# A change to a kernel

A Trainium2 kernel in Tile. Each change is traced through the code before it is run; then its result is given, and at the end why.

## The inputs

From the reference program:

~~~python
D_MODEL = 1024
BATCH = 1
SEQ = 1024
DEPTH = 1
MIX_WIDTH = D_MODEL
ATTN_WIDTH = MIX_WIDTH // 2
ATTN_HEADS = 8
ATTN_HEAD_DIM = ATTN_WIDTH // ATTN_HEADS
DILATED_PATTERNS = ((128, 1), (512, 4), (2048, 16))
ATTN_BLOCK = 128
ATTN_PAD_UNIT = ATTN_BLOCK * 16
HGRN_WIDTH = MIX_WIDTH - ATTN_WIDTH
HGRN_EXPAND = 128
HGRN_HEADS = HGRN_WIDTH // HGRN_EXPAND
HGRN_FDIM = HGRN_EXPAND
HGRN_IDIM = HGRN_WIDTH // HGRN_HEADS
HGRN_CHUNK = 64
D_FF = 2816
CONV_WIDTH = 3
NORM_EPS = 1e-6
IN_SIZES = (ATTN_WIDTH, ATTN_WIDTH, ATTN_WIDTH, HGRN_WIDTH, HGRN_WIDTH, HGRN_WIDTH, HGRN_WIDTH)
IN_TOTAL = sum(IN_SIZES)
IN_SPLITS = [sum(IN_SIZES[:j + 1]) for j in range(len(IN_SIZES) - 1)]
kernel_name = 'hybrid_dilated_attn_hgrn2_convglu'
_drawn_inputs = setup_inputs
def setup_inputs(seed: int = 0) -> dict:
    key = jax.random.key(seed)
    ks = jax.random.split(key, 13)
    f32 = jnp.float32
    nrm = lambda k, shape: jax.random.normal(k, shape, f32)
    return {
        'x': nrm(ks[0], (BATCH, SEQ, D_MODEL)),
        'norm1_g': 1.0 + 0.02 * nrm(ks[1], (DEPTH, D_MODEL)),
        'w_in': nrm(ks[2], (DEPTH, D_MODEL, IN_TOTAL)) * D_MODEL ** -0.5,
        'attn_norm_g': 1.0 + 0.02 * nrm(ks[3], (DEPTH, ATTN_WIDTH)),
        'hgrn_norm_g': 1.0 + 0.02 * nrm(ks[4], (DEPTH, HGRN_WIDTH)),
        'hgrn_lb_logits': 0.1 * nrm(ks[5], (DEPTH + 1, HGRN_WIDTH)),
        'w_out': nrm(ks[6], (DEPTH, MIX_WIDTH, D_MODEL)) * MIX_WIDTH ** -0.5,
        'norm2_g': 1.0 + 0.02 * nrm(ks[7], (DEPTH, D_MODEL)),
        'w_up': nrm(ks[8], (DEPTH, D_MODEL, 2 * D_FF)) * D_MODEL ** -0.5,
        'conv_w': nrm(ks[9], (DEPTH, CONV_WIDTH, D_FF)) * CONV_WIDTH ** -0.5,
        'conv_b': 0.02 * nrm(ks[10], (DEPTH, D_FF)),
        'w_down': nrm(ks[11], (DEPTH, D_FF, D_MODEL)) * D_FF ** -0.5,
        'final_norm_g': 1.0 + 0.02 * nrm(ks[12], (D_MODEL,)),
    }
def setup_inputs(seed=0):
    import zlib
    import numpy as np
    out = dict(_drawn_inputs(seed))
    spreads = {}
    factors = {'attn_norm_g': 4.947,
     'hgrn_norm_g': 8.0,
     'hgrn_lb_logits': 8.0,
     'norm2_g': 4.371,
     'conv_b': 6.374,
     'final_norm_g': 2.895}
    for name, (base, spread) in spreads.items():
        noise = np.random.default_rng([zlib.crc32(name.encode()), seed]).standard_normal(out[name].shape)
        drawn = base * np.exp(spread * noise) if base else spread * noise
        out[name] = __import__('jax').numpy.asarray(drawn.astype(out[name].dtype))
    for name, factor in factors.items():
        out[name] = (out[name] * factor).astype(out[name].dtype)
    return out
~~~

## The kernel

This version passes the check below. Parts that the changes do not touch are left out, as marked.

~~~python
import math
from contextlib import ExitStack
import concourse.bass as bass
import concourse.tile as tile
from concourse import mybir
from concourse._compat import with_exitstack
from concourse.masks import make_identity
F32 = mybir.dt.float32
F32R = mybir.dt.float32r
I32 = mybir.dt.int32
AF = mybir.ActivationFunctionType
ALU = mybir.AluOpType
PSUM = bass.MemoryType.PSUM
P = 128
SEQ = 1024
DM = 1024
NCT = DM // P
H2 = 512
NH = 8
DH = 64
NG = 4
NFF = 22
EPS = 1e-6
KS = 3
GB = 3
BIG = 1e30
V_G1 = 0
V_AG = 8
V_HG = 12
V_LB = 16
V_G2 = 24
V_CW = 32
V_CB = V_CW + 3 * NFF
V_GF = V_CB + NFF
V_N = V_GF + 8
def f32(ap):
    return ap.bitcast(F32)
class Ring:
    RAWS, DEPTH = 5, 5
    def __init__(self, nc, pool, plan):
        self.nc, self.pool = nc, pool
        self.plan, self.at, self.live, self.n = list(plan), 0, {}, 0
        self.raws = 0
        self.aside = {}
    def raw(self, src=None):
        t = self.pool.tile([P, H2], F32, tag="raw", name=f"raw{self.raws}", bufs=self.RAWS)
        self.raws += 1
        if src is not None:
            t = t[:, : src.shape[-1]]
            self.nc.sync.dma_start(t, src)
        return t
    def fill(self, count=99):
        while count and self.at < len(self.plan):
            key, src = self.plan[self.at]
            other = key in self.aside
            if (other and self.aside[key] is None) or (not other and self.n == self.DEPTH):
                return
            count -= 1
            i = self.at
            self.at += 1
            raw = src(self) if callable(src) else self.raw(src)
            w = raw.shape[-1]
            if other:
                hi, lo = self.aside[key](i)
            else:
                self.n += 1
                hi = self.pool.tile([P, H2], F32R, tag="whi", name=f"whi{i}", bufs=self.DEPTH)
                lo = self.pool.tile([P, H2], F32R, tag="wlo", name=f"wlo{i}", bufs=self.DEPTH)
            self.nc.scalar.copy(hi[:, :w], raw)
            self.nc.gpsimd.tensor_sub(lo[:, :w], raw, f32(hi[:, :w]))
            self.live[key] = (hi, lo)
    def get(self, key):
        return self.live[key]
    def done(self, key):
        del self.live[key]
        self.n -= key not in self.aside
        self.fill()
class Mix:
    def __init__(self, nc, w):
        self.nc, self.w = nc, w
    def part(self, i):
        return self.w[:, KS * P * i : KS * P * (i + 1)]
    def a11(self, ring):
        self.g0, self.v0, self.v1 = (ring.raw(self.part(i)) for i in range(3))
        return self.g0
    def s1(self, ring):
        self.s = ring.raw()[:, : KS * P]
        self.nc.vector.tensor_add(self.s, self.v0, self.v1)
        self.nc.vector.tensor_sub(self.v0, self.g0, self.v0)
        return self.s
    def s2(self, ring):
        self.nc.vector.tensor_sub(self.s, self.s, self.g0)
        return self.s
    def a12(self, ring):
        self.g1 = ring.raw(self.part(3))
        return self.g1
    def s3(self, ring):
        return self.v0
    def s4(self, ring):
        self.nc.vector.tensor_sub(self.s, self.g1, self.s)
        return self.s
    def a22(self, ring):
        return self.v1
class Fill:
    def __init__(self):
        self.q, self.credit = [], 0.0
    def add(self, *gens):
        self.q += gens
    def run(self, us=1e9):
        self.credit += us
        while self.q and self.credit > 0:
            c = next(self.q[0], None)
            if c is None:
                self.q.pop(0)
            else:
                self.credit -= c
        if us > 1e6:
            self.credit = 0.0
@with_exitstack
def hybrid_kernel(ctx: ExitStack, tc: tile.TileContext, xT, w_qk, w_tok, w_hg, w_out, w_up,
                  w_down, vecs, amask, hmask, out):
    nc = tc.nc
    PE, DVE, ACT, POOL = nc.tensor, nc.vector, nc.scalar, nc.gpsimd
    ctx.enter_context(tc.manual_schedule(engines={mybir.EngineType.PE}))
    def pool(name, side, **kw):
        return tc.tile_pool(name=name, bufs=1, side=side, reuse_waits="tile", **kw)
# ... lines 127 to 129 left out
    vec = cpool.tile([P, V_N], F32, name="vec")
    ident = cpool.tile([P, P], F32, name="ident")
    ones = cpool.tile([P, P], F32, name="ones")
    lb = cpool.tile([P, 2 * NG], F32, name="lb")
    epst = cpool.tile([P, 1], F32, name="epst")
    R1T = cpool.tile([P, 8], F32, name="R1T")
# ... lines 136 to 139 left out
    plan = []
    def want(key, src):
        plan.append(((key, 0), src[:, 0:H2]))
        plan.append(((key, 1), src[:, H2 : 2 * H2]))
    def want_tok(key, g):
        for i in range(4):
            plan.append(((key, i), w_tok[g, i // 2, :, (i % 2) * H2 : (i % 2 + 1) * H2]))
    def want_hg(kind, h):
        want((kind, h), w_hg[4 * {"hq": 0, "hf": 1, "hg": 2}[kind] + h])
# ... lines 149 to 169 left out
    for hf in range(2):
        for d in range(0, NCT, 2):
            for part in range(2):
                for e in (d, d + 1):
                    plan.append(((("out", hf, e), part), w_out[e, :, part * H2 : (part + 1) * H2]))
    def want_down(fs):
        for i in range(2):
            for f in fs:
                plan.append(((("dn", f), i), w_down[f, :, i * H2 : (i + 1) * H2]))
    def part(f, i):
        return w_up[f, :, KS * P * i : KS * P * i + (KS * P if i < 4 else H2)]
    for f in range(NFF):
        if f < 2:
            plan += [((x, f), part(f, i)) for x, i in (("a11", 0), ("a12", 3), ("pl", 4), ("a21", 1), ("a22", 2))]
        else:
            m = Mix(nc, w_up[f])
            plan += [((x, f), getattr(m, x)) for x in ("a11", "a12", "s1", "s2")]
            plan += [(("pl", f), part(f, 4))] + [((x, f), getattr(m, x)) for x in ("s4", "s3", "a22")]
        if f >= 2 and f % 2 == 0:
            want_down((f - 2, f - 1))
    want_down((NFF - 2, NFF - 1))
    ring = Ring(nc, ringp, plan)
    def col(j):
        return vec[:, j : j + 1]
    def rstd(y, ms, t, ss, inv):
        ACT.activation(t, ss, AF.Ln, bias=epst, scale=inv)
        ACT.activation(y, t, AF.Exp, scale=-0.5)
        DVE.tensor_scalar(ms, ss, inv, EPS, op0=ALU.mult, op1=ALU.add)
        DVE.tensor_mul(t, y, y)
        DVE.scalar_tensor_tensor(ms, t, -0.5, ms, op0=ALU.mult, op1=ALU.mult)
        DVE.scalar_tensor_tensor(y, ms, 1.5, y, op0=ALU.add, op1=ALU.mult)
        return y
    rv_cm = pool("rv", "right")
    rv = rv_cm.__enter__()
    def rtile(name, dt=F32):
        return rv.tile([P, H2], dt, tag="r", name=name, bufs=8)
    def vtile(shape, dt, name):
        return rv.tile(shape, dt, tag="v", name=name, bufs=2)
    u_cm = pool("u", "left")
    up_ = u_cm.__enter__()
    uhi = up_.tile([P, NCT, SEQ], F32R, name="uhi")
    ulo = up_.tile([P, NCT, SEQ], F32R, name="ulo")
    R1 = up_.tile([P, SEQ], F32, name="R1")
    ps1_cm = pool("ps1", "left", space=PSUM)
    ps1 = ps1_cm.__enter__()
    def bank(tag, name):
        return ps1.tile([P, H2], F32, tag=tag, name=name, bufs=2)
    at_cm = pool("at", "right")
    at = at_cm.__enter__()
    TB = 3
    def aside(i):
        return tuple(at.tile([P, H2], F32R, tag=x, name=f"{x}w{i}", bufs=TB) for x in ("th", "tl"))
    ring.aside = {(("qk", 1), i): aside for i in range(2)}
    early = [(x, 1) for x in ("a11", "a12", "pl")]
    for key in early:
        ring.aside[key] = None
    nc.sync.dma_start(vec, vecs)
    xts = {}
    for hf in range(2):
        xts[hf] = vtile([P, NCT, H2], F32, f"xt{hf}")
        for c in range(NCT):
            nc.sync.dma_start(xts[hf][:, c], xT[c, :, halves[hf]])
            if hf == 0 and c in (0, 3):
                ring.fill(2)
    ring.fill()
    sums = {}
    def scale_x(hf, c):
        t = halves[hf]
        x = xts[hf][:, c]
        ACT.mul(uhi[:, c, t], x, col(V_G1 + c))
        DVE.scalar_tensor_tensor(ulo[:, c, t], x, col(V_G1 + c), f32(uhi[:, c, t]), op0=ALU.mult, op1=ALU.subtract)
    def square_x(hf, c):
        x = xts[hf][:, c]
        if c == 0:
            sums[hf] = rtile(f"sums{hf}")
            ACT.activation(sums[hf], x, AF.Square)
        else:
            sq = rtile(f"sq{hf}_{c}")
            ACT.activation(sq, x, AF.Square)
            (POOL if c in (2, 4) else DVE).tensor_add(sums[hf], sums[hf], sq)
    def rms1(hf):
        ss = bank("t", f"ss{hf}")
        PE.matmul(ss, ones, sums[hf], start=True, stop=True)
        st = bank("t", f"sst{hf}")
        for i in range(4):
            PE.matmul(st[:, i : i + 1], sums[hf][:, i * P : (i + 1) * P], ones[:, 0:1], start=True, stop=True)
        rstd(R1[:, halves[hf]], rtile(f"ms{hf}"), rtile(f"rt{hf}"), ss, 1.0 / DM)
        tm = cpool.tile([P, 8], F32, name=f"rst{hf}")
        rstd(R1T[:, 4 * hf : 4 * hf + 4], tm[:, 0:4], tm[:, 4:8], st[:, 0:4], 1.0 / DM)
    for c in range(NCT):
        scale_x(0, c)
    for c in range(NCT):
        square_x(0, c)
    def dense(key, hf, evac, last, tag="mm"):
        t = halves[hf]
        ps = bank(tag, f"p{key}{hf}".translate({ord(x): "_" for x in "(', )"}))
# ... lines 266 to 274 left out
        evac(ps)
    def tok(key, t, evac, last):
        ps = bank("mm", f"p{key}_{t}")
        tk = slice(t * P, (t + 1) * P)
# ... lines 279 to 289 left out
        key = f"{kind}_{i}"
# ... lines 291 to 304 left out
    raw = {}
    vs = {}
    iv = None
    if True:
        mask = at.tile([P, SEQ], F32, name="mask")
        nc.sync.dma_start(mask, amask)
        NQ = 2
        kls = []
        for i in range(NQ):
            kl = at.tile([P, SEQ], F32R, name=f"kl{i}")
# ... lines 315 to 317 left out
        def qk_half(h, hf, last, tag="mm"):
            t = halves[hf]
            def evac(ps):
                if hf == 0:
                    qk[h] = (at.tile([P, SEQ], F32R, tag="qs", name=f"qs{h}", bufs=NQ),
                             at.tile([P, SEQ], F32R, tag="kh", name=f"kh{h}", bufs=NQ), kls[h % NQ])
                qs, kh, kl = qk[h]
                x = at.tile([P, H2], F32, tag="x", name=f"x{h}_{hf}")
# ... lines 326 to 333 left out
        def qk_block(h):
            return [qk_half(h, 0, False), qk_half(h, 1, True)]
        def v_evac(g):
            def evac(t, ps):
                if g not in vs:
                    vs[g] = vtile([P, 8, 4, P], F32R, f"v{g}")
                dst = vs[g][:, t]
                src = ps[:, :256].rearrange("p (h e) -> p h e", h=4)
                ACT.mul(dst[:, :, 0:64], src, R1T[:, t : t + 1])
                DVE.scalar_tensor_tensor(dst[:, :, 64:128], src, R1T[:, t : t + 1], f32(dst[:, :, 0:64]),
                                         op0=ALU.mult, op1=ALU.subtract)
            return evac
        def score_steps(h, j):
            Ps = []
            qs, kh, kl = qk[h]
            for i in range(2):
                qb = 2 * j + i
                n = (qb + 1) * P
                Pt = at.tile([P, (5 + i + 2 * (j % 2)) * P], F32, tag=f"P{j % 2}{i}", name=f"P{h}_{qb}")
                st = at.tile([P, 4], F32, tag="st", name=f"st{h}_{qb}", bufs=6)
                Ps.append(Pt)
                for k0 in range(0, n, H2):
                    w = min(n, k0 + H2) - k0
                    S = bank("s", f"S{h}_{qb}_{k0}")
# ... lines 358 to 373 left out
        def value_steps(h, j, Ps):
            A, B = Ps
            O = bank("o", f"O{h}_{j}")
            V = vs[h // 4]
            parts = {}
            def tr(i):
                T = bank("t", f"T{h}_{j}_{i}")
# ... lines 381 to 391 left out
                th = at.tile([P, H2], F32R, tag="th", name=f"th{h}_{j}_{i}", bufs=TB)
                tl = at.tile([P, H2], F32R, tag="tl", name=f"tl{h}_{j}_{i}", bufs=TB)
# ... lines 394 to 396 left out
            def pv(i):
                th, tl = parts.pop(i)
                last = i == j
                v0, v1 = V[:, 2 * i, h % 4, :], V[:, 2 * i + 1, h % 4, :]
                PE.matmul(O[:, 0:256], v0, th[:, 0:256], start=(i == 0), stop=False)
                PE.matmul(O[:, 0:256], v0, tl[:, 0:256], start=False, stop=False)
                o_, m_ = (O[:, 0:256], slice(256, 512)) if not last else (O[:, 128:256], slice(256, 384))
                PE.matmul(o_, v1, th[:, m_], start=False, stop=False)
                PE.matmul(o_, v1, tl[:, m_], start=False, stop=last)
            def end():
                ot = at.tile([64, 256], F32, tag="ot", name=f"ot{h}_{j}", bufs=2)
                ACT.copy(ot, O[64:128, 0:256])
                r0 = 64 * (h % 2)
                DVE.tensor_add(raw[h // 2, j // 2][r0 : r0 + 64, (j % 2) * 256 : (j % 2 + 1) * 256], O[0:64, 0:256], ot)
# ... lines 411 to 417 left out
        def late_pv():
            pv, i, end = pending.pop(0)
            pv(i)
            if end:
                end()
        def iv_evac(g):
            def evac(t, ps):
                nonlocal iv
                if iv is None:
                    iv = vtile([P, 8, 512], F32, "iv")
                ACT.mul(iv[:, t, 256 * g : 256 * (g + 1)], ps[:, :256], R1T[:, t : t + 1])
            return evac
        lo4, hi4, all8 = range(4), range(4, 8), range(8)
        v0 = [tok("V0", t, v_evac(0), t == 7) for t in all8]
        for hf in range(2):
# ... lines 433 to 496 left out
    attn_lo = mix.tile([P, 4, SEQ], F32R, name="attn_lo")
    rec_hi0 = mix.tile([P, 4, H2], F32R, name="rec_hi0")
    def gtile(name, dt=F32):
        return mix.tile([P, H2], dt, tag="g", name=name, bufs=4)
# ... lines 501 to 503 left out
    with pool("hg", "right") as hg:
        hm = hg.tile([P, P], I32, name="hm")
        nc.sync.dma_start(hm, hmask)
        def ht(tag, nm, bufs=1):
            return hg.tile([P, H2], F32, tag=tag, name=nm, bufs=bufs)
        def sigmoid(dst, src):
            ACT.activation(dst, src, AF.Exp, scale=-1.0)
            ACT.activation(dst, dst, AF.Ln, bias=1.0)
            ACT.activation(dst, dst, AF.Exp, scale=-1.0)
        gate = {}
        def f_half(h, hf, last):
            def evac(ps):
                nm = f"{h}_{hf}"
                A, B = ht("A", "A" + nm, 2), ht("B", "B" + nm, 2)
                DVE.tensor_mul(A, ps, R1[:, halves[hf]])
                DVE.tensor_scalar_max(A, A, -40.0)
                sigmoid(A, A)
                DVE.tensor_scalar(A, A, lb[:, NG + h : NG + h + 1], lb[:, h : h + 1], op0=ALU.mult, op1=ALU.add)
                DVE.tensor_scalar(B, A, -1.0, 1.0, op0=ALU.mult, op1=ALU.add)
                ACT.activation(A, A, AF.Ln)
                gate[h, hf] = [A, B]
            return dense(("hf", h), hf, evac, last)
        def q_half(h, hf, last):
            def evac(ps):
                nm = f"{h}_{hf}"
                E, F = ht("E", "E" + nm, 2), ht("F", "F" + nm)
                DVE.tensor_mul(E, ps, R1[:, halves[hf]])
                DVE.tensor_scalar_max(F, E, -40.0)
                sigmoid(F, F)
                POOL.tensor_mul(E, E, F)
                gate[h, hf].append(E)
            return dense(("hq", h), hf, evac, last)
        G = {}
        def g_half(h, hf, last):
            def evac(ps):
                nm = f"{h}_{hf}"
                g_, F = gtile("G" + nm) if h < 2 else rtile("G" + nm), ht("F", "Fg" + nm)
                DVE.tensor_mul(g_, ps, R1[:, halves[hf]])
                DVE.tensor_scalar_max(F, g_, -40.0)
                sigmoid(F, F)
                POOL.tensor_mul(g_, g_, F)
                G[h, hf] = g_
            return dense(("hg", h), hf, evac, last)
        def attn_norm(hf):
# ... lines 548 to 557 left out
            R = rstd(ht("rs_y", f"ray{hf}"), ht("rs_m", f"ram{hf}"), ht("F", f"rat{hf}"), ss, 1.0 / 512)
# ... lines 559 to 568 left out
        tm = hg.tile([P, NG], F32, name="lb_m")
        e01 = hg.tile([P, 2 * NG], F32, name="lb_e")
# ... lines 571 to 578 left out
        AT = hg.tile([P, 4, P], F32, name="AT")
        POOL.memset(AT, 0.0)
        state = {}
        def recur(h, hf):
            A, B, E = gate.pop((h, hf))
            nm = f"{h}_{hf}"
            C = ht("C", "C" + nm)
# ... lines 586 to 589 left out
            sm = hg.tile([P, 12], F32, tag="sm", name=f"sm{nm}", bufs=2)
# ... lines 591 to 593 left out
            ex = hg.tile([P, 12], F32, tag="ex", name=f"ex{nm}", bufs=2)
# ... lines 595 to 622 left out
            U = ht("rs_m", f"U{nm}").rearrange("p (c t) -> p c t", c=4)
# ... lines 624 to 631 left out
            if hf == 0:
                state[h] = hg.tile([P, P], F32, tag="carry", name=f"carry{h}", bufs=2)
# ... lines 634 to 647 left out
            R = rstd(ht("rs_y", f"rhy{nm}"), ht("rs_m", f"rhm{nm}"), ht("kT", f"rht{nm}"), ss, 1.0 / P)
# ... lines 649 to 653 left out
        def split_rec(hf):
            if hf == 1:
                rec_hi[1] = vtile([P, 4, H2], F32R, "rec_hi1")
            for h in range(NG):
                g_ = G.pop((h, hf))
                rec_lo[h, hf] = (gtile if hf else rtile)(f"rl{h}_{hf}", F32R)
                ACT.copy(rec_hi[hf][:, h], g_)
                DVE.tensor_sub(rec_lo[h, hf], g_, f32(rec_hi[hf][:, h]))
        def weave(chain, us, n, other=None, skip=0):
            for i, _ in enumerate(chain):
                fill.run(us / n)
                if other and i >= skip:
                    next(other, None)
            fill.run()
        norms = [attn_norm(hf) for hf in range(2)]
        for hf in range(2):
# ... lines 670 to 687 left out
        h_ = hp.tile([P, NCT, SEQ], F32, name="h")
        op_cm = pool("op", "left")
        op = op_cm.__enter__()
        def otile(tag, name, bufs):
            return op.tile([P, H2], F32, tag=tag, name=name, bufs=bufs)
        accs = {}
        def out_pair(hf, d0):
            t = halves[hf]
            ps, xr = {}, {}
            for part in range(2):
                for d in (d0, d0 + 1):
                    key = ("out", hf, d)
                    if part == 0:
                        xr[d] = otile("g", f"xr{hf}_{d}", GB)
                        nc.sync.dma_start(xr[d], xT[d, :, t])
                        ps[d] = bank("mm", f"po{hf}_{d}")
                    hi, lo = ring.get((key, part))
                    for c in range(4):
                        s = slice(c * P, (c + 1) * P)
                        if part == 0:
                            mhi, mlo = attn_hi[:, c, t], attn_lo[:, c, t]
                        else:
                            mhi, mlo = rec_hi[hf][:, c], rec_lo[c, hf]
                        PE.matmul(ps[d], hi[:, s], mhi, start=(part == 0 and c == 0), stop=False)
                        PE.matmul(ps[d], hi[:, s], mlo, start=False, stop=False)
                        PE.matmul(ps[d], lo[:, s], mhi, start=False, stop=(part == 1 and c == 3))
                        if c == 3:
                            ring.done((key, part))
                        yield 0.65
                    if part == 1:
                        DVE.tensor_add(h_[:, d, t], ps[d], xr[d])
                        sq = None if d == 0 else otile("w", f"sq2_{hf}_{d}", 2)
                        if d == 0:
                            accs[hf] = otile("q", f"acc{hf}", 2)
                            ACT.activation(accs[hf], h_[:, d, t], AF.Square)
                        else:
                            ACT.activation(sq, h_[:, d, t], AF.Square)
                            if d < NCT - 1:
                                POOL.tensor_add(accs[hf], accs[hf], sq)
                            else:
                                accs[hf, 1] = sq
        split_rec(0)
        fill.add(*[out_pair(0, d) for d in range(0, NCT, 2)])
        weave(recur(NG - 1, 1), 41.5, 5)
        split_rec(1)
    u2_cm = [pool(f"u2{hf}", "left") for hf in range(2)]
    u2 = [None, None]
    def norm2(hf):
        t = halves[hf]
        ss = bank("t", f"ss2_{hf}")
        PE.matmul(ss, ones, accs[hf], start=True, stop=False)
        PE.matmul(ss, ones, accs[hf, 1], start=False, stop=True)
        yield
        R = rstd(*(otile("cv", f"r2{x}_{hf}", 3) for x in "ymt"), ss, 1.0 / DM)
        for c in range(NCT):
            uf = otile("w", f"uf2_{hf}_{c}", 2)
            DVE.scalar_tensor_tensor(uf, h_[:, c, t], col(V_G2 + c), R, op0=ALU.mult, op1=ALU.mult)
            hi, lo = u2[hf][c]
            ACT.copy(hi, uf)
            DVE.tensor_sub(lo, uf, f32(hi))
        yield
    def operand(hf, n, tag):
        hi = u2p[hf].tile([P, n, H2], F32R, tag=tag + "h", name=f"{tag}h{hf}")
        lo = u2p[hf].tile([P, n, H2], F32R, tag=tag + "l", name=f"{tag}l{hf}")
        return [(hi[:, c], lo[:, c]) for c in range(n)]
    u2p = [u2_cm[0].__enter__()]
    u2[0] = operand(0, NCT, "b1")
    fill.add(*[out_pair(1, d) for d in range(0, NCT, 2)])
    fill.run(2.0)
    weave(norm2(0), 41.5, 2)
    mix_cm.__exit__(None, None, None)
    rv_cm.__exit__(None, None, None)
    u2p.append(u2_cm[1].__enter__())
    b12 = operand(1, KS, "b12")
    u2[1] = b12 + operand(1, NCT - KS, "b22")
    b11, b21, b22 = u2[0][0:KS], u2[0][KS : 2 * KS], u2[1][KS : 2 * KS]
    T = {x: operand(1, KS, f"T{x}") for x in (1, 2, 3)}
    with pool("ff", "right") as ff:
        acts = {}
        psu = psd = None
        def act_pair(name):
            return tuple(ff.tile([P, H2], F32R, tag=x, name=f"{x}{name}", bufs=6) for x in ("ahi", "alo"))
        for key in early:
            ring.aside[key] = lambda i: act_pair(f"w{i}")
        ring.fill()
        def prod(ps, key, rhs, start, stop, last, at=0):
            hi, lo = ring.get(key)
            for n, (bhi, blo) in enumerate(rhs):
                s = slice(at + n * P, at + (n + 1) * P)
                PE.matmul(ps, hi[:, s], bhi, start=(start and n == 0), stop=False)
                PE.matmul(ps, hi[:, s], blo, start=False, stop=False)
                PE.matmul(ps, lo[:, s], bhi, start=False, stop=(stop and n == len(rhs) - 1))
            if last:
                ring.done(key)
        def plain(f, which, hf, last, ps):
            u = u2[hf]
            for i, x in enumerate(("a11", "a12") if which == "g" else ("a21", "a22")):
                prod(ps, (x, f), u[i * KS : (i + 1) * KS], i == 0, False, last)
            prod(ps, ("pl", f), u[2 * KS :], False, True, last and which == "v", 0 if which == "g" else 256)
        gates = {}
        def conv(f, hf, g, src, val):
            gates[hf] = g
            cv = otile("cv", f"cv{f}_{hf}", 3)
            ACT.activation(cv, src, AF.Identity, bias=col(V_CB + f), scale=col(V_CW + 2 * NFF + f))
            def tap(j, dst, x):
                DVE.scalar_tensor_tensor(dst, x, col(V_CW + j * NFF + f), dst, op0=ALU.mult, op1=ALU.add)
            tap(1, cv[:, 1:], g[:, : H2 - 1])
            tap(0, cv[:, 2:], g[:, : H2 - 2])
            if hf:
                tap(1, cv[:, 0:1], gates[0][:, H2 - 1 :])
                tap(0, cv[:, 0:2], gates[0][:, H2 - 2 :])
            ACT.activation(cv, cv, AF.Gelu)
            DVE.tensor_mul(cv, val(), cv)
            ahi, alo = acts[f, hf] = act_pair(f"{f}_{hf}")
            ACT.copy(ahi, cv)
            DVE.tensor_sub(alo, cv, f32(ahi))
        def plain_conv(f, hf, pg, pv):
            g = otile("g", f"g{f}_{hf}", GB)
            ACT.copy(g, pg)
            conv(f, hf, g, pg, lambda: pv)
        def joined(tag, name, pair):
            x = otile(tag, name, 2)
            DVE.tensor_add(x, f32(pair[0]), f32(pair[1]))
            return x
        def split(pair, x):
            ACT.copy(pair[0], x)
            POOL.tensor_sub(pair[1], x, f32(pair[0]))
        def sums_123(c):
            x12 = joined("q", f"x12_{c}", b12[c])
            x11 = joined("w", f"x11_{c}", b11[c])
            t1 = otile("w", f"t1_{c}", 2)
            DVE.tensor_sub(t1, x12, x11)
            split(T[1][c], t1)
            x22 = joined("q", f"x22_{c}", b22[c])
            DVE.tensor_sub(x22, x22, x12)
            split(T[3][c], x22)
            DVE.tensor_add(x22, x22, x11)
            split(T[2][c], x22)
        def sums_4(c):
            x2 = joined("w", f"t2_{c}", T[2][c])
            x21 = joined("q", f"x21_{c}", b21[c])
            DVE.tensor_sub(x21, x21, x2)
            split(T[4][c], x21)
        n2 = norm2(1)
        p0 = {"g": bank("mm", "p0g"), "v": bank("mm", "p0v")}
        plain(0, "g", 0, False, p0["g"])
        next(n2)
        next(n2)
        plain(0, "v", 0, False, p0["v"])
        p1 = bank("s", "p1g0")
        plain(1, "g", 0, False, p1)
        tc.keep_in_program_order(ACT.preload_act_table_set("gelu_and_others"))
        plain_conv(0, 0, p0["g"], p0["v"])
        q0 = {"g": bank("s", "p1g"), "v": bank("o", "p1v")}
        for which in "gv":
            plain(0, which, 1, True, q0[which])
        plain_conv(0, 1, q0["g"], q0["v"])
        p1 = {("g", 0): p1}
        for which, hf in (("g", 1), ("v", 0), ("v", 1)):
            p1[which, hf] = bank("t" if which == "v" else "o", f"p1{which}{hf}")
            plain(1, which, hf, hf == 1, p1[which, hf])
            if which == "g":
                for c in range(KS):
                    sums_123(c)
        for hf in range(2):
            plain_conv(1, hf, p1["g", hf], p1["v", hf])
        ps1_cm.__exit__(None, None, None)
        T[4] = operand(1, KS, "b12")
        for c in range(KS):
            sums_4(c)
        with pool("psu", "left", space=PSUM) as psu, pool("psd", "left", space=PSUM) as psd:
            def up(f):
                def ps(x):
                    return psu.tile([P, H2], F32, tag="u", name=f"p{x}_{f}", bufs=6)
                pl0, pl1 = u2[0][2 * KS :], u2[1][2 * KS :]
                g0, g1 = otile("g", f"g{f}_0", GB), None
                q, w = otile("q", f"q{f}", 2), otile("w", f"w{f}", 2)
                p1 = ps(1)
                prod(p1, ("a11", f), b11, True, True, True)
                ACT.copy(g0, p1)
                p2 = ps(2)
                prod(p2, ("a12", f), b21, True, False, True)
                p5 = ps(5)
                prod(p5, ("s1", f), T[1], True, True, True)
                p6 = ps(6)
                prod(p6, ("s2", f), T[2], True, True, True)
                DVE.tensor_add(q, p6, g0)
                DVE.tensor_add(w, p5, q)
                prod(p2, ("pl", f), pl0, False, True, False, 0)
                DVE.tensor_add(g0, p2, g0)
                p3 = ps(3)
                prod(p3, ("s4", f), b22, True, False, True)
                prod(p3, ("pl", f), pl1, False, True, False, 0)
                g1 = otile("g", f"g{f}_1", GB)
                DVE.tensor_add(g1, p3, w)
                p8 = ps(8)
                prod(p8, ("pl", f), pl1, True, True, False, 256)
                p7 = ps(7)
                prod(p7, ("s3", f), T[3], True, True, True)
                DVE.tensor_add(w, p8, w)
                DVE.tensor_add(q, p7, q)
                DVE.tensor_add(w, p7, w)
                p4 = ps(4)
                prod(p4, ("pl", f), pl0, True, False, True, 256)
                prod(p4, ("a22", f), T[4], False, True, True)
                def val0():
                    DVE.tensor_add(q, p4, q)
                    return q
                conv(f, 0, g0, g0, val0)
                conv(f, 1, g1, g1, lambda: w)
            def down_block(fs, d, t, name, ps=None):
                w = t.stop - t.start
                hf = t.start // H2
                a = slice(t.start % H2, t.start % H2 + w)
                s = slice((d % 4) * P, (d % 4 + 1) * P)
                if ps is None:
                    ps = psd.tile([P, H2], F32, tag="d", name=name, bufs=2)
                for n, f in enumerate(fs):
                    hi, lo = ring.get((("dn", f), d // 4))
                    ahi, alo = acts[f, hf]
                    PE.matmul(ps[:, :w], hi[:, s], ahi[:, a], start=(n == 0), stop=False)
                    PE.matmul(ps[:, :w], hi[:, s], alo[:, a], start=False, stop=False)
                    PE.matmul(ps[:, :w], lo[:, s], ahi[:, a], start=False, stop=(n == len(fs) - 1))
                DVE.tensor_add(h_[:, d, t], ps[:, :w], h_[:, d, t])
            def down(fs):
                for d in range(NCT):
                    for hf in range(2):
                        down_block(fs, d, halves[hf], f"pd{fs[0]}_{hf}_{d}")
                    if d % 4 == 3:
                        for f in fs:
                            ring.done((("dn", f), d // 4))
            for f in range(2, NFF):
                up(f)
                if f % 2 == 0:
                    down((f - 2, f - 1))
            tc.keep_in_program_order(ACT.preload_act_table_set("natural_log_exp_and_others"))
            pieces = [slice(0, 512), slice(512, 768), slice(768, 1024)]
            def final(k):
                t = pieces[k]
                w = t.stop - t.start
                ss = psu.tile([P, H2], F32, tag="u", name=f"ssf{k}", bufs=6)
                for i in range(4):
                    PE.matmul(ss[:, :w], ones, facc[k][i], start=(i == 0), stop=(i == 3))
                R, ms, tt = (otile("cv", f"rf{x}_{k}", 3) for x in "ymt")
                rstd(R[:, :w], ms[:, :w], tt[:, :w], ss[:, :w], 1.0 / DM)
                yield
                for d in range(NCT):
                    (POOL if d % 3 == 2 else DVE).tensor_mul(h_[:, d, t], h_[:, d, t], R[:, :w])
                    nc.sync.dma_start(out[d, :, t], h_[:, d, t])
                    yield
            facc = {}
            tail = iter(())
            for k, t in enumerate(pieces):
                w = t.stop - t.start
                facc[k] = [None] * 4
                for d in range(NCT):
                    ps = None if d % 2 else psu.tile([P, H2], F32, tag="u", name=f"pdl{k}_{d}", bufs=6)
                    down_block((NFF - 2, NFF - 1), d, t, f"pdl{k}_{d}", ps)
                    i = d - 4 if d >= 6 else d % 2
                    if facc[k][i] is None:
                        facc[k][i] = otile("qw"[i % 2], f"facc{k}_{i}", 2)[:, :w]
                        ACT.activation(facc[k][i], h_[:, d, t], AF.Square)
                    else:
                        sq = otile("g", f"sqf{k}_{d}", GB)[:, :w]
                        ACT.activation(sq, h_[:, d, t], AF.Square)
                        (DVE if i else POOL).tensor_add(facc[k][i], facc[k][i], sq)
                    ACT.mul(h_[:, d, t], h_[:, d, t], col(V_GF + d))
                    if d >= 2:
                        next(tail, None)
                for _ in tail:
                    pass
                tail = final(k)
            for _ in tail:
                pass
    u2_cm[1].__exit__(None, None, None)
    u2_cm[0].__exit__(None, None, None)
    op_cm.__exit__(None, None, None)
    hp_cm.__exit__(None, None, None)
_ARGS = ["xT", "w_qk", "w_tok", "w_hg", "w_out", "w_up", "w_down", "vecs", "amask", "hmask"]
def _layout(inputs):
    import numpy as np
    a = {k: np.asarray(v) for k, v in inputs.items()}
    c = np.ascontiguousarray
    x, w_in = a["x"][0], a["w_in"][0]
    d = {"xT": c(x.T).reshape(8, P, SEQ)}
    def blocks(w, n):
        return c(w.reshape(8, P, n, P).transpose(2, 1, 0, 3)).reshape(n, P, 1024)
    wq, wk = w_in[:, 0:512].reshape(DM, 8, 1, 64), w_in[:, 512:1024].reshape(DM, 8, 1, 64)
    d["w_qk"] = blocks(np.concatenate([wq, wk], axis=2).reshape(DM, 1024), 8)
    wt = np.stack([w_in[:, 1024:1536], w_in[:, 2560:3072]])
    d["w_tok"] = c(wt.reshape(2, 2, 4, P, 2, 256).transpose(0, 4, 1, 3, 2, 5)).reshape(4, 2, P, 1024)
    d["w_hg"] = blocks(np.concatenate([w_in[:, 1536:2560], w_in[:, 3072:3584]], axis=1), 12)
    d["w_out"] = blocks(a["w_out"][0], 8)
    g, v = blocks(a["w_up"][0], 44).reshape(2, NFF, P, 1024)
    k = KS * P
    d["w_up"] = c(np.concatenate([g[..., :k], v[..., :k], v[..., k : 2 * k], g[..., k : 2 * k], g[..., 2 * k :],
                                  v[..., 2 * k :]], axis=2))
    d["w_down"] = c(a["w_down"][0]).reshape(NFF, P, DM)
    rows = [a["norm1_g"][0].reshape(8, P), a["attn_norm_g"][0].reshape(4, P), a["hgrn_norm_g"][0].reshape(4, P),
            a["hgrn_lb_logits"].reshape(8, P), a["norm2_g"][0].reshape(8, P), a["conv_w"][0].reshape(66, P),
            a["conv_b"][0].reshape(22, P), a["final_norm_g"].reshape(8, P)]
    d["vecs"] = c(np.concatenate(rows, axis=0).T)
    dist = np.arange(P)[:, None] + SEQ - P - np.arange(SEQ)[None, :]
    n = ((dist >= 0) & (dist <= 128)).astype(np.int64) + ((dist >= 0) & (dist <= 512) & (dist % 4 == 0)) \
        + ((dist >= 0) & (dist <= 2048) & (dist % 16 == 0))
    d["amask"] = np.where(n > 0, np.log(np.maximum(n, 1)), -BIG).astype(np.float32)
    d["hmask"] = (np.arange(P)[:, None] <= np.arange(P)[None, :]).astype(np.int32)
    return d
def kernel(**inputs):
    import numpy as np
    import concourse.bacc as _bacc
    import concourse.tile as _tile
# ... lines 1000 to 1004 left out
    for name in _ARGS:
        v = lay[name]
        arrays[f"in_{name}_dram"] = v
        args.append(nc.dram_tensor(f"in_{name}_dram", v.shape, _mybir.dt.from_np(v.dtype), kind="ExternalInput").ap())
    args.append(nc.dram_tensor("out_0_dram", (8, P, SEQ), F32, kind="ExternalOutput").ap())
# ... lines 1010 to 1015 left out
~~~

## The check

Each version is built for the chip and then run in the instruction-level simulator with its race detector on. The run must end, and the outputs must be finite and agree with the reference within bounds. A version can fail by a data race, a semaphore race, a deadlock, NaN or inf, wrong values, a read of memory that it has not written, or a refusal by the build. The simulator fills memory that was never written with NaN and refuses most reads of bytes that still belong to an earlier tile. Tile gives a tile its slot at its first write; tiles of one tag take their slots in the order in which the code first writes them, while other ready work may be reordered; a deadlock over slots is found when the kernel is built.

## Change 1, to the kernel above

~~~diff
--- before.py
+++ after.py
@@ -21,8 +21,7 @@
 NG = 4
 NFF = 22
 EPS = 1e-6
-KS = 3
-GB = 3
+KS = 4
 BIG = 1e30
 V_G1 = 0
 V_AG = 8
@@ -79,12 +78,12 @@
     def __init__(self, nc, w):
         self.nc, self.w = nc, w
     def part(self, i):
-        return self.w[:, KS * P * i : KS * P * (i + 1)]
+        return self.w[:, H2 * i : H2 * (i + 1)]
     def a11(self, ring):
         self.g0, self.v0, self.v1 = (ring.raw(self.part(i)) for i in range(3))
         return self.g0
     def s1(self, ring):
-        self.s = ring.raw()[:, : KS * P]
+        self.s = ring.raw()
         self.nc.vector.tensor_add(self.s, self.v0, self.v1)
         self.nc.vector.tensor_sub(self.v0, self.g0, self.v0)
         return self.s
@@ -177,14 +176,13 @@
             for f in fs:
                 plan.append(((("dn", f), i), w_down[f, :, i * H2 : (i + 1) * H2]))
     def part(f, i):
-        return w_up[f, :, KS * P * i : KS * P * i + (KS * P if i < 4 else H2)]
+        return w_up[f, :, H2 * i : H2 * (i + 1)]
     for f in range(NFF):
         if f < 2:
-            plan += [((x, f), part(f, i)) for x, i in (("a11", 0), ("a12", 3), ("pl", 4), ("a21", 1), ("a22", 2))]
+            plan += [((x, f), part(f, i)) for x, i in (("a11", 0), ("a12", 3), ("a21", 1), ("a22", 2))]
         else:
             m = Mix(nc, w_up[f])
-            plan += [((x, f), getattr(m, x)) for x in ("a11", "a12", "s1", "s2")]
-            plan += [(("pl", f), part(f, 4))] + [((x, f), getattr(m, x)) for x in ("s4", "s3", "a22")]
+            plan += [((x, f), getattr(m, x)) for x in ("a11", "a12", "s1", "s2", "s4", "s3", "a22")]
         if f >= 2 and f % 2 == 0:
             want_down((f - 2, f - 1))
     want_down((NFF - 2, NFF - 1))
@@ -220,9 +218,7 @@
     def aside(i):
         return tuple(at.tile([P, H2], F32R, tag=x, name=f"{x}w{i}", bufs=TB) for x in ("th", "tl"))
     ring.aside = {(("qk", 1), i): aside for i in range(2)}
-    early = [(x, 1) for x in ("a11", "a12", "pl")]
-    for key in early:
-        ring.aside[key] = None
+    ring.aside["a12", 1] = None
     nc.sync.dma_start(vec, vecs)
     xts = {}
     for hf in range(2):
@@ -698,7 +694,7 @@
                 for d in (d0, d0 + 1):
                     key = ("out", hf, d)
                     if part == 0:
-                        xr[d] = otile("g", f"xr{hf}_{d}", GB)
+                        xr[d] = otile("g", f"xr{hf}_{d}", 2)
                         nc.sync.dma_start(xr[d], xT[d, :, t])
                         ps[d] = bank("mm", f"po{hf}_{d}")
                     hi, lo = ring.get((key, part))
@@ -716,9 +712,9 @@
                         yield 0.65
                     if part == 1:
                         DVE.tensor_add(h_[:, d, t], ps[d], xr[d])
-                        sq = None if d == 0 else otile("w", f"sq2_{hf}_{d}", 2)
+                        sq = None if d == 0 else otile("w", f"sq2_{hf}_{d}", 1)
                         if d == 0:
-                            accs[hf] = otile("q", f"acc{hf}", 2)
+                            accs[hf] = otile("q", f"acc{hf}", 1)
                             ACT.activation(accs[hf], h_[:, d, t], AF.Square)
                         else:
                             ACT.activation(sq, h_[:, d, t], AF.Square)
@@ -738,9 +734,9 @@
         PE.matmul(ss, ones, accs[hf], start=True, stop=False)
         PE.matmul(ss, ones, accs[hf, 1], start=False, stop=True)
         yield
-        R = rstd(*(otile("cv", f"r2{x}_{hf}", 3) for x in "ymt"), ss, 1.0 / DM)
+        R = rstd(*(otile(tag, f"r2{x}_{hf}", n) for x, tag, n in (("y", "cv", 2), ("m", "cv", 2), ("t", "w", 1))), ss, 1.0 / DM)
         for c in range(NCT):
-            uf = otile("w", f"uf2_{hf}_{c}", 2)
+            uf = otile("wq"[c % 2], f"uf2_{hf}_{c}", 1)
             DVE.scalar_tensor_tensor(uf, h_[:, c, t], col(V_G2 + c), R, op0=ALU.mult, op1=ALU.mult)
             hi, lo = u2[hf][c]
             ACT.copy(hi, uf)
@@ -766,28 +762,25 @@
         acts = {}
         psu = psd = None
         def act_pair(name):
-            return tuple(ff.tile([P, H2], F32R, tag=x, name=f"{x}{name}", bufs=6) for x in ("ahi", "alo"))
-        for key in early:
-            ring.aside[key] = lambda i: act_pair(f"w{i}")
+            return tuple(ff.tile([P, H2], F32R, tag=x, name=f"{x}{name}", bufs=5) for x in ("ahi", "alo"))
+        ring.aside["a12", 1] = lambda i: act_pair(f"w{i}")
         ring.fill()
-        def prod(ps, key, rhs, start, stop, last, at=0):
+        def prod(ps, key, rhs, start, stop, last):
             hi, lo = ring.get(key)
             for n, (bhi, blo) in enumerate(rhs):
-                s = slice(at + n * P, at + (n + 1) * P)
+                s = slice(n * P, (n + 1) * P)
                 PE.matmul(ps, hi[:, s], bhi, start=(start and n == 0), stop=False)
                 PE.matmul(ps, hi[:, s], blo, start=False, stop=False)
                 PE.matmul(ps, lo[:, s], bhi, start=False, stop=(stop and n == len(rhs) - 1))
             if last:
                 ring.done(key)
         def plain(f, which, hf, last, ps):
-            u = u2[hf]
             for i, x in enumerate(("a11", "a12") if which == "g" else ("a21", "a22")):
-                prod(ps, (x, f), u[i * KS : (i + 1) * KS], i == 0, False, last)
-            prod(ps, ("pl", f), u[2 * KS :], False, True, last and which == "v", 0 if which == "g" else 256)
+                prod(ps, (x, f), u2[hf][i * KS : (i + 1) * KS], i == 0, i == 1, last)
         gates = {}
         def conv(f, hf, g, src, val):
             gates[hf] = g
-            cv = otile("cv", f"cv{f}_{hf}", 3)
+            cv = otile("cv", f"cv{f}_{hf}", 2)
             ACT.activation(cv, src, AF.Identity, bias=col(V_CB + f), scale=col(V_CW + 2 * NFF + f))
             def tap(j, dst, x):
                 DVE.scalar_tensor_tensor(dst, x, col(V_CW + j * NFF + f), dst, op0=ALU.mult, op1=ALU.add)
@@ -802,30 +795,29 @@
             ACT.copy(ahi, cv)
             DVE.tensor_sub(alo, cv, f32(ahi))
         def plain_conv(f, hf, pg, pv):
-            g = otile("g", f"g{f}_{hf}", GB)
+            g = otile("g", f"g{f}_{hf}", 2)
             ACT.copy(g, pg)
             conv(f, hf, g, pg, lambda: pv)
-        def joined(tag, name, pair):
-            x = otile(tag, name, 2)
+        def joined(tag, name, n, pair):
+            x = otile(tag, name, n)
             DVE.tensor_add(x, f32(pair[0]), f32(pair[1]))
             return x
         def split(pair, x):
             ACT.copy(pair[0], x)
             POOL.tensor_sub(pair[1], x, f32(pair[0]))
         def sums_123(c):
-            x12 = joined("q", f"x12_{c}", b12[c])
-            x11 = joined("w", f"x11_{c}", b11[c])
-            t1 = otile("w", f"t1_{c}", 2)
-            DVE.tensor_sub(t1, x12, x11)
-            split(T[1][c], t1)
-            x22 = joined("q", f"x22_{c}", b22[c])
-            DVE.tensor_sub(x22, x22, x12)
-            split(T[3][c], x22)
-            DVE.tensor_add(x22, x22, x11)
-            split(T[2][c], x22)
+            x12 = joined("q", f"x12_{c}", 1, b12[c])
+            x = joined("g", f"x22_{c}", 2, b22[c])
+            DVE.tensor_sub(x, x, x12)
+            split(T[3][c], x)
+            x11 = joined("w", f"x11_{c}", 1, b11[c])
+            DVE.tensor_sub(x12, x12, x11)
+            split(T[1][c], x12)
+            DVE.tensor_add(x, x, x11)
+            split(T[2][c], x)
         def sums_4(c):
-            x2 = joined("w", f"t2_{c}", T[2][c])
-            x21 = joined("q", f"x21_{c}", b21[c])
+            x2 = joined("w", f"t2_{c}", 1, T[2][c])
+            x21 = joined("q", f"x21_{c}", 1, b21[c])
             DVE.tensor_sub(x21, x21, x2)
             split(T[4][c], x21)
         n2 = norm2(1)
@@ -857,41 +849,29 @@
             sums_4(c)
         with pool("psu", "left", space=PSUM) as psu, pool("psd", "left", space=PSUM) as psd:
             def up(f):
-                def ps(x):
-                    return psu.tile([P, H2], F32, tag="u", name=f"p{x}_{f}", bufs=6)
-                pl0, pl1 = u2[0][2 * KS :], u2[1][2 * KS :]
-                g0, g1 = otile("g", f"g{f}_0", GB), None
-                q, w = otile("q", f"q{f}", 2), otile("w", f"w{f}", 2)
-                p1 = ps(1)
-                prod(p1, ("a11", f), b11, True, True, True)
-                ACT.copy(g0, p1)
-                p2 = ps(2)
-                prod(p2, ("a12", f), b21, True, False, True)
-                p5 = ps(5)
-                prod(p5, ("s1", f), T[1], True, True, True)
-                p6 = ps(6)
-                prod(p6, ("s2", f), T[2], True, True, True)
-                DVE.tensor_add(q, p6, g0)
-                DVE.tensor_add(w, p5, q)
-                prod(p2, ("pl", f), pl0, False, True, False, 0)
-                DVE.tensor_add(g0, p2, g0)
-                p3 = ps(3)
-                prod(p3, ("s4", f), b22, True, False, True)
-                prod(p3, ("pl", f), pl1, False, True, False, 0)
-                g1 = otile("g", f"g{f}_1", GB)
-                DVE.tensor_add(g1, p3, w)
-                p8 = ps(8)
-                prod(p8, ("pl", f), pl1, True, True, False, 256)
-                p7 = ps(7)
-                prod(p7, ("s3", f), T[3], True, True, True)
-                DVE.tensor_add(w, p8, w)
-                DVE.tensor_add(q, p7, q)
-                DVE.tensor_add(w, p7, w)
-                p4 = ps(4)
-                prod(p4, ("pl", f), pl0, True, False, True, 256)
-                prod(p4, ("a22", f), T[4], False, True, True)
+                def one(i, x, rhs):
+                    prod(ps[i], (x, f), rhs, True, True, True)
+                ps = {}
+                for i in (1, 2, 5, 6, 3, 7, 4):
+                    ps[i] = psu.tile([P, H2], F32, tag="u", name=f"p{i}_{f}", bufs=5)
+                g0, q, w = otile("g", f"g{f}_0", 2), otile("q", f"q{f}", 1), otile("w", f"w{f}", 1)
+                one(1, "a11", b11)
+                ACT.copy(g0, ps[1])
+                one(2, "a12", b21)
+                one(5, "s1", T[1])
+                one(6, "s2", T[2])
+                DVE.tensor_add(q, ps[6], g0)
+                DVE.tensor_add(g0, ps[2], g0)
+                DVE.tensor_add(w, ps[5], q)
+                one(3, "s4", b22)
+                g1 = otile("g", f"g{f}_1", 2)
+                DVE.tensor_add(g1, ps[3], w)
+                one(7, "s3", T[3])
+                DVE.tensor_add(q, ps[7], q)
+                DVE.tensor_add(w, ps[7], w)
+                one(4, "a22", T[4])
                 def val0():
-                    DVE.tensor_add(q, p4, q)
+                    DVE.tensor_add(q, ps[4], q)
                     return q
                 conv(f, 0, g0, g0, val0)
                 conv(f, 1, g1, g1, lambda: w)
@@ -901,7 +881,7 @@
                 a = slice(t.start % H2, t.start % H2 + w)
                 s = slice((d % 4) * P, (d % 4 + 1) * P)
                 if ps is None:
-                    ps = psd.tile([P, H2], F32, tag="d", name=name, bufs=2)
+                    ps = psd.tile([P, H2], F32, tag="d", name=name, bufs=3)
                 for n, f in enumerate(fs):
                     hi, lo = ring.get((("dn", f), d // 4))
                     ahi, alo = acts[f, hf]
@@ -925,30 +905,37 @@
             def final(k):
                 t = pieces[k]
                 w = t.stop - t.start
-                ss = psu.tile([P, H2], F32, tag="u", name=f"ssf{k}", bufs=6)
+                ss = psu.tile([P, H2], F32, tag="u", name=f"ssf{k}", bufs=5)
                 for i in range(4):
                     PE.matmul(ss[:, :w], ones, facc[k][i], start=(i == 0), stop=(i == 3))
-                R, ms, tt = (otile("cv", f"rf{x}_{k}", 3) for x in "ymt")
+                R, ms, tt = (ttile(x, f"rf{x}_{k}", 2) for x in "ymt")
                 rstd(R[:, :w], ms[:, :w], tt[:, :w], ss[:, :w], 1.0 / DM)
                 yield
                 for d in range(NCT):
                     (POOL if d % 3 == 2 else DVE).tensor_mul(h_[:, d, t], h_[:, d, t], R[:, :w])
                     nc.sync.dma_start(out[d, :, t], h_[:, d, t])
                     yield
+            u2_cm[1].__exit__(None, None, None)
+            u2_cm[0].__exit__(None, None, None)
+            op_cm.__exit__(None, None, None)
+            tp_cm = pool("tail", "left")
+            tp = tp_cm.__enter__()
+            def ttile(tag, name, bufs):
+                return tp.tile([P, H2], F32, tag=tag, name=name, bufs=bufs)
             facc = {}
             tail = iter(())
             for k, t in enumerate(pieces):
                 w = t.stop - t.start
                 facc[k] = [None] * 4
                 for d in range(NCT):
-                    ps = None if d % 2 else psu.tile([P, H2], F32, tag="u", name=f"pdl{k}_{d}", bufs=6)
+                    ps = None if d % 2 else psu.tile([P, H2], F32, tag="u", name=f"pdl{k}_{d}", bufs=5)
                     down_block((NFF - 2, NFF - 1), d, t, f"pdl{k}_{d}", ps)
                     i = d - 4 if d >= 6 else d % 2
                     if facc[k][i] is None:
-                        facc[k][i] = otile("qw"[i % 2], f"facc{k}_{i}", 2)[:, :w]
+                        facc[k][i] = ttile(f"acc{i}", f"facc{k}_{i}", 2)[:, :w]
                         ACT.activation(facc[k][i], h_[:, d, t], AF.Square)
                     else:
-                        sq = otile("g", f"sqf{k}_{d}", GB)[:, :w]
+                        sq = ttile("sq", f"sqf{k}_{d}", 4)[:, :w]
                         ACT.activation(sq, h_[:, d, t], AF.Square)
                         (DVE if i else POOL).tensor_add(facc[k][i], facc[k][i], sq)
                     ACT.mul(h_[:, d, t], h_[:, d, t], col(V_GF + d))
@@ -959,9 +946,7 @@
                 tail = final(k)
             for _ in tail:
                 pass
-    u2_cm[1].__exit__(None, None, None)
-    u2_cm[0].__exit__(None, None, None)
-    op_cm.__exit__(None, None, None)
+    tp_cm.__exit__(None, None, None)
     hp_cm.__exit__(None, None, None)
 _ARGS = ["xT", "w_qk", "w_tok", "w_hg", "w_out", "w_up", "w_down", "vecs", "amask", "hmask"]
 def _layout(inputs):
@@ -978,10 +963,8 @@
     d["w_tok"] = c(wt.reshape(2, 2, 4, P, 2, 256).transpose(0, 4, 1, 3, 2, 5)).reshape(4, 2, P, 1024)
     d["w_hg"] = blocks(np.concatenate([w_in[:, 1536:2560], w_in[:, 3072:3584]], axis=1), 12)
     d["w_out"] = blocks(a["w_out"][0], 8)
-    g, v = blocks(a["w_up"][0], 44).reshape(2, NFF, P, 1024)
-    k = KS * P
-    d["w_up"] = c(np.concatenate([g[..., :k], v[..., :k], v[..., k : 2 * k], g[..., k : 2 * k], g[..., 2 * k :],
-                                  v[..., 2 * k :]], axis=2))
+    g, v = blocks(a["w_up"][0], 44).reshape(2, NFF, P, 2, H2)
+    d["w_up"] = c(np.concatenate([g[:, :, 0], v[:, :, 0], v[:, :, 1], g[:, :, 1]], axis=2))
     d["w_down"] = c(a["w_down"][0]).reshape(NFF, P, DM)
     rows = [a["norm1_g"][0].reshape(8, P), a["attn_norm_g"][0].reshape(4, P), a["hgrn_norm_g"][0].reshape(4, P),
             a["hgrn_lb_logits"].reshape(8, P), a["norm2_g"][0].reshape(8, P), a["conv_w"][0].reshape(66, P),
~~~

### Trace

1. The diff, hunk by hunk.
 - `KS` goes 3 to 4, and `GB` is removed (tag `g` now gets literal 2).
 - `Mix.part`, `s1` and the outer `part` use full 512-column pieces; `w_up` keeps 2048 columns.
 - The plan loses `pl`; `early` becomes the single key `("a12", 1)`.
 - `out_pair`: `g` 3 to 2 slots, `w` 2 to 1, `q` 2 to 1.
 - `norm2`: the `t` tile moves from `cv` to `w`; `uf` alternates `w` and `q`, one slot each; `cv` 3 to 2.
 - `act_pair`: 6 to 5. `prod` and `plain` lose the `at` offset and the `pl` product.
 - `sums_123` is reordered, with x22 on `g`. `up` has seven products on five `u` banks; `psd` gets three.
 - The tail uses a new pool `tail`, entered after `u2`, `op` are exited.
 - `_layout` packs four halves per `f`.

2. Layout and algebra. `blocks(...).reshape(2, NFF, P, 2, H2)` gives `g[:, :, 0]` of shape [22, 128, 512], and the concatenation order is g0, v0, v1, g1. Parts 0, 1, 2, 3 are thus a11, a21, a22, a12, as the plan and `Mix` ask. `sums_123` forms T3 = B22-B12, T1 = B12-B11, then T2 = T3+B11. `sums_4` forms B21-T2. In `up`, q = p6+p1, g0 = p2+p1, w = p5+q, g1 = p3+w, then p7 goes to q and w, and `val0` adds p4. These are the four Winograd blocks with the sign of T4 turned, so the values are right.

3. Space in SBUF. T1 to T3 grow from 3 to 4 chunks: three operands, one chunk each, two tiles of 2048 bytes, which is 12288 bytes more. `g`, `q`, `w` and `cv` give back one 2048-byte slot each, 8192 bytes, and `ahi`, `alo` give back one each, 4096 bytes. The net is 0. `b12` plus `b22` still hold eight chunks. The tail pool is (6 + 8 + 4) * 2048 = 36864 bytes, against at least 65536 released with the two `u2` pools. PSUM is 5 + 3 = 8 banks, the whole memory, with `ps1` exited first. All of it fits.

4. Does every `ring.get` find its key? At the `ring.fill()` in `ff`, all out weights are done. Live are a11, a12, a21, a22 of f=0 and a11 of f=1, so `n` = 5, plus a12 of f=1 set aside. `plain(1, "g", 0)` finds both of its keys. Finishing f=0 loads a21, a22 of f=1 and a11, a12 of f=2; finishing f=1 loads s1, s2, s4. `up(2)` asks in that order and s3, a22 arrive at the first two `done` calls. No key is missing.

5. Raw slots. For one `Mix`, a11 takes three, a12 one, s1 one: five, equal to `RAWS`. s2 is the last read of `g0`, which frees a slot for the next raw after a22. Removing `pl` lessens the pressure.

6. Act slots. First-write order: the a12 weight, 0_0, 0_1, 1_0, 1_1, 2_0, 2_1. 2_0 takes the weight's slot after `plain(1, "g", 1)`. 2_1 waits for 0_0, freed by `down((0, 1))`. Does that product wait on 2_1? It reads acts of f=0 and f=1 only, and the products of `up(2)` before it do not read acts. It resolves; f=4 is alike, with 4_1 waiting for `down((2, 3))`.

7. Tag `q`, now one slot. Which tiles are first written there, in code order, around `norm2(0)`?
 - `acc0` is written in `out_pair(0, 0)` and last read by `PE.matmul(ss, ones, accs[hf], ...)` in `norm2(0)`.
 - `fill.add(*[out_pair(1, d) ...])` and `fill.run(2.0)` emit four yields of 0.65: part 0 of d=0, no acc yet.
 - `weave(norm2(0), 41.5, 2)`: the first step of the generator emits the two `ss` matmuls and stops at the first `yield`. Then `fill.run(20.75)` starts from credit about -0.6, reaching 20.15, and emits about 31 further yields.
 - A pair has 16 yields. After its twelfth, part 1 of d=0 is complete and `accs[hf] = otile("q", f"acc{hf}", 1)` makes `acc1`, written by `ACT.activation(accs[hf], ..., AF.Square)`. So `acc1` is written in the code inside this run.
 - Only then does the second step of `norm2(0)` run, with `uf = otile("wq"[c % 2], f"uf2_{hf}_{c}", 1)`. `uf2_0_1` is on `q`, behind `acc1`.

8. When is `acc1` released? `out_pair(1, ...)` adds into it on POOL for d=1 to 6, and its last reader is `PE.matmul(ss, ones, accs[hf], start=True, stop=False)` in `norm2(1)`. That generator is made by `n2 = norm2(1)`, but its first step is `next(n2)` after `plain(0, "g", 0, False, p0["g"])`.

9. What does `plain(0, "g", 0)` read? `prod(ps, ("a11", 0), u2[0][0:4], ...)`, chunk 1 in its second trip. Chunk 1 of `u2[0]` is written by `ACT.copy(hi, uf)` and `DVE.tensor_sub(lo, uf, ...)` from `uf2_0_1`. PE is in `tc.manual_schedule(engines={mybir.EngineType.PE})`, so its instructions keep program order. The ring:
 - `uf2_0_1` waits for the only `q` slot, held by `acc1`;
 - `acc1` waits for the `ss2_1` matmul;
 - that matmul stands on PE behind the products of `plain(0, "g", 0)`;
 - those wait for chunk 1, hence for `uf2_0_1`.

10. Could reordering break it? If `uf2_0_1` took the slot before `acc1` it would, but tiles of one tag are first written in code order. The old code gave `q` two slots, only for `acc0` and `acc1`, and kept `uf` on `w`; that separation is what went away. No other tag can serve, since `uf` of odd c always names `q`.

11. Tag `w`, one slot: `sq2_0_7` is freed by the `ss2_0` matmul, then sq2_1_1 to sq2_1_3, `r2t_0`, the even `uf` tiles, then sq2_1_4 to sq2_1_7. `sq2_1_7` comes after all `uf2_0` tiles in code, so it holds up only later tiles. `r2t_0` dies at the end of `rstd` before `uf2_0_0`. No cycle here.

12. The remaining places. `up` allocates seven banks on five slots, but slots are given at first write: p7 and p4 take those of p1 and p6, both read by then. In the tail, `acc` and `sq` have their own tags. The lines of `dense`, `tok` and attention left out do not touch `q`.

13. Weighing. Values, layout, space and the ring hold. The `q` cycle of steps 7 to 9 depends on no timing: slot order and PE order are both fixed. The forecast is a deadlock over slots, found at build.

Verdict before the run: it deadlocks (chance of passing: 3 in 100).

### Result

The version deadlocked.

~~~text
DeadlockException: Deadlock detected!
Tile uf2_0_1_6196 (needed by I-6197, InstTensorScalarPtr from kernel.py::740) is waiting for a slot of tag 'q' of pool 'op' (bufs=1); all of that tag's slots are held by acc1_6052.
Tile whi130_6546 (needed by I-6548, InstTensorCopy from kernel.py::68) is waiting for a slot of tag 'whi' of pool 'ring' (bufs=5); all of that tag's slots are held by whi124_6281, whi125_6306, whi126_6327, whi127_6345, whi128_6367.
Tile raw135_6602 (needed by I-6603, InstDMACopy from kernel.py::49) is waiting for a slot of tag 'raw' of pool 'ring' (bufs=5); all of that tag's slots are held by raw130_6544, raw131_6562, raw132_6580, raw133_6582, raw134_6584.
If the tiles on a line above must be live at the same time, raise bufs= for their tag or give some of them another tag.
  line 993, in kernel: with _tile.TileContext(nc) as tc:
~~~

## Trying a fix

Steps 7 to 9 found this fault: `uf2_0_1` waits for the one `q` slot that `acc1` holds. Lines `whi130` and `raw135` are followers of the stalled products. The repair must keep `uf` off `q`; tag `w` supplies that within the same space.

~~~diff
--- before.py
+++ after.py
@@ -737,5 +737,5 @@
         R = rstd(*(otile(tag, f"r2{x}_{hf}", n) for x, tag, n in (("y", "cv", 2), ("m", "cv", 2), ("t", "w", 1))), ss, 1.0 / DM)
         for c in range(NCT):
-            uf = otile("wq"[c % 2], f"uf2_{hf}_{c}", 1)
+            uf = otile("w", f"uf2_{hf}_{c}", 1)
             DVE.scalar_tensor_tensor(uf, h_[:, c, t], col(V_G2 + c), R, op0=ALU.mult, op1=ALU.mult)
             hi, lo = u2[hf][c]
~~~

On `w`, `sq2_1_3` ends at its add into `acc1`, `r2t_0` ends inside `rstd`, and each `uf` ends at its split, none behind a later product. `sq2_1_4` to `sq2_1_7` then follow, and the `ss2_1` matmul can run before `norm2(1)` needs `w`. Space is unchanged. The risk is a later fault that this deadlock hid, in `up` or the tail pool; the slot counts there close on paper. Chance of passing: 88 in 100.

The patched version passed the check.

The run confirms that the deadlock is gone with `uf` on `w`, in the check; it was not run on a chip. The patch cures the fault and keeps the change's space, but gives up the alternation of `uf` over two tags, so each `uf` tile waits for the one before it. In `norm2(1)` that was not needed: `acc1` has had its last read there. By the same slot rule a second `q` slot would also break this cycle, since `uf2_0_1` could take the slot of `acc0` after the `ss2_0` matmul; so the sentence above that the repair "must keep `uf` off `q`" is too strong. That mend costs 2048 bytes per partition; it was not run, and whether the memory has room for it is not shown.

## Why change 1 failed

The deciding rule comes from the stated check and the code: the tiles of a tag take its slots in the order in which the code first writes them, and `manual_schedule` keeps PE in program order. Before the change, `q` had two slots and `uf` lay on `w`, so no `uf` tile stood behind an accumulator.

On a chip. The build stops while the instructions are being ordered, so no program exists and nothing reaches a chip.

The trace in hindsight. The forecast was right, by the real cause: steps 7 to 9 name the same two tiles and tag as the message, and the patched version passes with `uf` off `q`.

Step 10 is false in "only for `acc0` and `acc1`": the old code also put `x12`, `x22`, `x21`, the `q` of `up` and half of the `facc` tiles on `q`, though later in the code.

The recounts hold: 12288 bytes against 8192 plus 4096, 36864 bytes for the tail, and 4 plus about 31 yields.

The patched version keeps the layout, products, five act slots and tail, which settles those doubts for the check.

To carry over. When a change lowers a tag's slot count or moves another tile onto it, list that tag's first writes in emitted order, woven generators included. Then check, for each tile that finds every slot held, that at least one holder can be released without work that needs the waiting tile or a later tile of the tag. An engine kept in program order, which holds a last reader behind such work, is one way for this to fail.
